# A change to a kernel

A Trainium2 kernel in raw Bass. Each change is traced through the code before it is run; then its result is given, and at the end why.

## The inputs

From the reference program:

~~~python
D_MODEL = 1024
BATCH = 1
SEQ = 256
DEPTH = 2
GRID_W = 64
CTX_LEN = 256
N_EVEN = (DEPTH + 1) // 2
N_ODD = DEPTH // 2
N_MOD = 6
A_HEAD_DIM = 64
A_WIDTH = D_MODEL // 2
A_HEADS = A_WIDTH // A_HEAD_DIM
DECAY_RANK = 64
ICLR_RANK = 64
GATE_RANK = 128
DECAY_SCALE = math.exp(-0.5)
GN_EPS = 64e-5
A_PROJ = 3 * A_WIDTH + 2 * DECAY_RANK + 2 * ICLR_RANK + GATE_RANK
A_SPLITS = (A_WIDTH, 2 * A_WIDTH, 3 * A_WIDTH,
            3 * A_WIDTH + DECAY_RANK, 3 * A_WIDTH + 2 * DECAY_RANK,
            3 * A_WIDTH + 2 * DECAY_RANK + ICLR_RANK, 3 * A_WIDTH + 2 * DECAY_RANK + 2 * ICLR_RANK)
B_WIDTH = D_MODEL // 2
B_BLOCK_DIM = 64
B_BLOCKS = B_WIDTH // B_BLOCK_DIM
CONV_W = 4
LRU_C = 8.0
EVEN_PROJ = A_PROJ + 2 * B_WIDTH
EVEN_MIX = A_WIDTH + B_WIDTH
C_QK_DIM = 64
C_V_DIM = 2 * C_QK_DIM
C_HEADS = D_MODEL // C_V_DIM
C_WIDTH = C_HEADS * C_V_DIM
Q_BLOCK = 128
ROPE_BASE = 10000.0
N_KEYS = 128
N_EXPERTS = N_KEYS * N_KEYS
PEER_HEADS = 8
PEER_QDIM = 256
~~~

The reference program's inputs, by name, type and shape:

~~~text
x: float32 [1, 256, 1024]
c: float32 [1, 1024]
ctx: float32 [1, 256, 1024]
c_ctx: float32 [1024]
w_mod: float32 [2, 1024, 6144]
b_mod: float32 [2, 6144]
even_w_in: float32 [1, 1024, 2944]
even_mu: float32 [1, 1920]
even_w_out: float32 [1, 1024, 1024]
rwkv_w0: float32 [1, 2, 512]
rwkv_w_up: float32 [1, 2, 64, 512]
rwkv_a0: float32 [1, 2, 512]
rwkv_a_up: float32 [1, 2, 64, 512]
rwkv_g_up: float32 [1, 128, 512]
rwkv_k_k: float32 [1, 512]
rwkv_k_a: float32 [1, 512]
rwkv_r_k: float32 [1, 8, 64]
rwkv_ln_w: float32 [1, 512]
rwkv_ln_b: float32 [1, 512]
lru_conv_w: float32 [1, 4, 512]
lru_conv_b: float32 [1, 512]
lru_wa: float32 [1, 2, 8, 64, 64]
lru_ba: float32 [1, 2, 512]
lru_wx: float32 [1, 2, 8, 64, 64]
lru_bx: float32 [1, 2, 512]
lru_lam: float32 [1, 2, 512]
attn_w_qkv: float32 [1, 1024, 3072]
attn_q_g: float32 [1, 64]
attn_k_g: float32 [1, 64]
attn_lam_q1: float32 [1, 64]
attn_lam_k1: float32 [1, 64]
attn_lam_q2: float32 [1, 64]
attn_lam_k2: float32 [1, 64]
attn_sub_g: float32 [1, 128]
attn_w_o: float32 [1, 1024, 1024]
peer_w_q: float32 [2, 1024, 2048]
peer_keys: float32 [2, 2, 128, 128]
peer_u: float32 [2, 16384, 1024]
peer_v: float32 [2, 16384, 1024]
~~~

## The kernel

This version passes the check below. Parts that the changes do not touch are left out, as marked.

~~~python
import math
from contextlib import ExitStack
import numpy as np
import concourse.bass as bass
from concourse import mybir
F32 = mybir.dt.float32
U32 = mybir.dt.uint32
ALU = mybir.AluOpType
ACT = mybir.ActivationFunctionType
AX = mybir.AxisListType.X
P = 128
D = 1024
# ... lines 13 to 16 left out
HEADS = 8
HD = 64
AW = HEADS * HD
# ... lines 20 to 31 left out
TOPK = 16
NKEYS = 128
# ... lines 34 to 36 left out
class Chain:
    def __init__(self, eng, sem):
        self.eng, self.sem, self.n = eng, sem, 0
    def __call__(self, ins):
        ins.then_inc(self.sem, 1)
        self.n = self.n + 1
        self.eng.wait_ge(self.sem, self.n)
class Phase:
# ... lines 45 to 50 left out
    def sb(self, name, shape, dt=F32):
        return self.stack.enter_context(self.nc.sbuf_tensor(f"{name}_{Phase.made}", shape, dt))
# ... lines 53 to 58 left out
    def __exit__(self, *why):
        if why[0] is None and self.handles:
# ... lines 61 to 63 left out
def constants():
# ... lines 65 to 81 left out
    for axis, pos in enumerate((n // 64, n % 64)):
        ang = (pos[:, None].astype(np.float32) * inv[None].astype(np.float32)).astype(np.float64)
# ... lines 84 to 86 left out
    return {
# ... lines 88 to 93 left out
        "c_iota": np.tile(np.arange(TOPK, dtype=f), (P, 1)),
        "c_rope": np.ascontiguousarray(tab.reshape(2, P, 2, 64).transpose(1, 0, 2, 3)),
    }
def modulation(nc, a, mod, scol, ones):
    RING, BANKS, SPLIT = 3, 4, 4
    with Phase(nc) as ph:
# ... lines 100 to 109 left out
        with nc.Block() as block:
# ... lines 111 to 137 left out
            def _(dve):
                step = Chain(dve, own)
# ... lines 140 to 187 left out
def row_of(mod, layer, seg, part):
    return mod[layer, seg, part * D:(part + 1) * D].partition_broadcast(P)
def normalise(nc, ident, X, tiles, mod, layer, shift, scale, hT, h):
    nt = len(tiles)
    with Phase(nc) as ph:
# ... lines 193 to 199 left out
        with nc.Block() as block:
            @block.sync
            def _(sp):
                for seg in segs:
                    for i, part in enumerate((shift, scale)):
                        sp.dma_start(bc[:, seg, i], row_of(mod, layer, seg, part)).then_inc(bc_in, 16)
            @block.scalar
            def _(act):
                for i, t in enumerate(tiles):
                    if i >= 2:
                        act.wait_ge(ss_done, i - 1)
                    nc.scalar.activation(squares[:, i % 2], X[:, t], ACT.Square, accum_out=ss[:, i:i + 1]).then_inc(ss_done, 1)
# ... lines 212 to 219 left out
            def _(dve):
                step = Chain(dve, own)
# ... lines 222 to 224 left out
                step(nc.vector.reciprocal(ss[:], ss[:]))
# ... lines 226 to 240 left out
def project_even(nc, a, ident, zT, paR, rkv, kk, low, xb, gateF, mod, scol, ones):
# ... lines 242 to 246 left out
    with Phase(nc) as ph:
# ... lines 248 to 267 left out
        with nc.Block() as block:
# ... lines 269 to 355 left out
            def _(dve):
                step = Chain(dve, own)
# ... lines 358 to 361 left out
                mod_step = Chain(dve, mod_own)
# ... lines 363 to 380 left out
                def kk_of(tile):
# ... lines 382 to 384 left out
                    step(nc.vector.tensor_reduce(ss[:, tile], sq[:].rearrange("p (h d) -> p h d", h=HEADS), AX, ALU.add))
                for c in range(IN_CHUNKS):
# ... lines 387 to 398 left out
                    if c == SCALE_AT:
                        dve.wait_ge(std_done, 1)
                        step(nc.vector.reciprocal(ss[:], ss[:]))
                        for tile in range(TILES):
                            x = kk[:, tile].rearrange("p (h d) -> p h d", h=HEADS)
                            step(nc.vector.tensor_tensor(x, x, ss[:, tile].unsqueeze(2).broadcast_to([P, HEADS, HD]), ALU.mult))
# ... lines 405 to 427 left out
def rglru(nc, a, xb, gateF, yT):
    with Phase(nc) as ph:
# ... lines 430 to 444 left out
        with nc.Block() as block:
# ... lines 446 to 459 left out
            def _(act):
                act.wait_ge(spx, 1)
                nc.scalar.activation(sp_a[:], sp_a[:], ACT.Exp, scale=-1.0).then_inc(spe, 1)
                act.wait_ge(spe, 1)
                nc.scalar.activation(sp_a[:], sp_a[:], ACT.Ln, bias=1.0).then_inc(spl, 1)
                def gates(u):
# ... lines 466 to 468 left out
                    for g in range(2):
                        nc.scalar.activation(th[:, u % 2, g], ps[:, 2 * (u % 2) + g], ACT.Tanh, scale=0.5,
                                             bias=gcol[:, g, u:u + 1]).then_inc(th_done, 1)
                gates(0)
                for u in range(8):
# ... lines 474 to 478 left out
                    nc.scalar.activation(aa[:, u], la[:, u % 2], ACT.Exp).then_inc(a_done, 1)
                    nc.scalar.activation(tn[:, u % 2, 0], la[:, u % 2], ACT.Tanh, scale=-1.0).then_inc(a_done, 1)
                    nc.scalar.activation(tn[:, u % 2, 1], la[:, u % 2], ACT.Exp, scale=2.0).then_inc(a_done, 1)
# ... lines 482 to 486 left out
            def _(dve):
                step = Chain(dve, own)
# ... lines 489 to 530 left out
def rwkv_scan(nc, a, ident, low, rkv, kk, O, KT):
    UNITS = [(0, 0), (1, 1), (0, 1), (1, 0), (0, 2), (1, 3), (0, 3), (1, 2)]
    NU = len(UNITS)
# ... lines 534 to 536 left out
    with Phase(nc) as ph:
# ... lines 538 to 548 left out
        ex = ph.sb("ex", [P, 3, AW])
# ... lines 550 to 562 left out
        X = ph.sb("X", [P, HEADS, P])
# ... lines 564 to 568 left out
        S = ph.sb("S", [P, 2, PAIRS, HD])
        S0 = ph.sb("S0", [P, PAIRS, HD])
        ps = ph.ps
        (c_in, lr_zero, state_zero, heads_zero, pre_done, lora_mm, lora_th, lw_done, na_done, sums_mm, exp_done, ends_mm, ends_done, q_done, rb_done, bn_done, kb_done, qb_done,
         tr_mm, tr_done, pool_own, dve_own, ae_mm, bf_mm, seen_done, bv_mm, bv_done, init_done, x_mm, x_done, y_mm, y_done,
         wu_mm, wu_low, wu_high, r_mm, r_done, g_mm, g_done, s0_done, s_mm, s_done, o_mm, o_done) = ph.sems(
            "c_in", "lr_zero", "state_zero", "heads_zero", "pre_done", "lora_mm", "lora_th", "lw_done", "na_done", "sums_mm", "exp_done", "ends_mm", "ends_done", "q_done", "rb_done",
            "bn_done", "kb_done", "qb_done", "tr_mm", "tr_done", "rwkv_pool", "rwkv_dve", "ae_mm", "bf_mm", "seen_done", "bv_mm", "bv_done",
            "init_done", "x_mm", "x_done", "y_mm", "y_done", "wu_mm", "wu_low", "wu_high", "r_mm", "r_done", "g_mm",
            "g_done", "s0_done", "s_mm", "s_done", "o_mm", "o_done")
# ... lines 579 to 586 left out
        with nc.Block() as block:
            @block.sync
            def _(sp):
                for dst, src in ((tri[:], a["c_tri"]), (ends_w[:], a["c_ends"]), (seen[:], a["c_seen"]), (level[:], a["c_level"]),
                                 (blocks[:], a["c_blocks"]), (k_a[:], a["rows"][:, 1]), (up[:], a["up"])):
                    sp.dma_start(dst, src).then_inc(c_in, 16)
            @block.tensor
            def _(pe):
# ... lines 595 to 608 left out
                def turn(n, part):
                    d, t = UNITS[n]
                    if 0 in part:
                        pe.wait_ge(exp_done, 3 * n + 3)
# ... lines 613 to 616 left out
                    for i in part:
                        src, ready = operands[i]
# ... lines 619 to 623 left out
                        for p in range(PAIRS):
                            m = nc.tensor.transpose(ps[:, 6 + i % 2, p * P:(p + 1) * P], src[:, p * P:(p + 1) * P], ident[:])
# ... lines 626 to 638 left out
                for n, (d, t) in enumerate(UNITS):
# ... lines 640 to 647 left out
                    for i in range(4):
                        if n >= 1 and i == 0:
                            pe.wait_ge(s_done, n)
# ... lines 651 to 722 left out
            def _(act):
# ... lines 724 to 732 left out
                def sums(n):
# ... lines 734 to 736 left out
                    nc.scalar.activation(ex[:, 0], ps[:, 6], ACT.Exp).then_inc(exp_done, 1)
                    nc.scalar.activation(ex[:, 1], ps[:, 6], ACT.Exp, scale=-1.0).then_inc(exp_done, 1)
                    act.wait_ge(sums_mm, 2 * n + 2)
                    nc.scalar.activation(ex[:, 2], ps[:, 7], ACT.Exp).then_inc(exp_done, 1)
                def turn(n, part):
                    b = n % 2
                    if 0 in part:
                        act.wait_ge(ends_mm, n + 1)
                        nc.scalar.activation(ends[:, b], ps[:, 7, 0:2 * PAIRS].rearrange("p (a b) -> p a b", b=2), ACT.Exp).then_inc(ends_done, 1)
                    for i in part:
# ... lines 747 to 782 left out
            def _(pool):
                step = Chain(pool, pool_own)
                tt = nc.gpsimd.tensor_tensor
                def prepare(n):
# ... lines 787 to 794 left out
                    step(tt(t1[:], t1[:], k_a[:], ALU.mult))
                    step(tt(t1[:], t1[:], k, ALU.mult))
                    step(tt(t1[:], k, t1[:], ALU.subtract))
                    if seen_tile[t] == n:
                        step(nc.gpsimd.tensor_copy(KT[:, t], t1[:]))
                    else:
                        step(tt(KT[:, t], KT[:, t], t1[:], ALU.add))
                    step(tt(na[:], na[:], kk[:, t], ALU.mult))
                    pool.wait_ge(exp_done, 3 * n + 3)
# ... lines 804 to 808 left out
                    tt(qt[:], kk[:, t], ex[:, 2], ALU.mult).then_inc(q_done, 1)
                    tt(rb[:], r, ex[:, 0], ALU.mult).then_inc(rb_done, 1)
                    tt(bn[:, b], na[:], ex[:, 1], ALU.mult).then_inc(bn_done, 1)
                    tt(kb[:, b], t1[:], ex[:, 1], ALU.mult).then_inc(kb_done, 1)
                    tt(qb[:, b, :, 0], split(kk[:, t]), split(ex[:, 2]), ALU.mult).then_inc(qb_done, 1)
# ... lines 814 to 827 left out
                for n in range(NU):
                    if n >= 1:
                        pool.wait_ge(wu_mm, n)
                    for x in (T, TT):
                        nc.gpsimd.tensor_copy(x[:], ident[:].unsqueeze(1).broadcast_to([P, HEADS, P])).then_inc(init_done, 1)
# ... lines 833 to 835 left out
            def _(dve):
                step = Chain(dve, dve_own)
                dve.wait_ge(c_in, 16 * 7)
                dve.wait_ge(state_zero, 1)
                for n, (d, t) in enumerate(UNITS):
# ... lines 841 to 843 left out
                    for x, src, mm in ((0, NE, ae_mm), (1, BF, bf_mm)):
                        for i in range(4):
# ... lines 846 to 848 left out
                            nc.vector.tensor_tensor(src[:, h:h + 3:2].rearrange("p h a t -> p h (a t)"),
                                                    ps[:, bank].rearrange("p (h t) -> p h t", h=2),
                                                    seen[:, d].unsqueeze(1).broadcast_to([P, 2, 2 * P]), ALU.mult).then_inc(seen_done, 1)
                    dve.wait_ge(init_done, 2 * n + 2)
                    dve.wait_ge(seen_done, 8 * n + 8)
                    for lv in range(LEVELS):
                        mask = level[:, d, lv].unsqueeze(1).broadcast_to([P, 4, P])
                        maskT = level[:, 1 - d, lv].unsqueeze(1).broadcast_to([P, 4, P])
# ... lines 857 to 867 left out
                    mid = ends[:, b, :, 0:1].broadcast_to([P, PAIRS, HD])
                    tail = ends[:, b, :, 1:2].broadcast_to([P, PAIRS, HD])
# ... lines 870 to 884 left out
                    step(nc.vector.tensor_tensor(GT, ps[:, 4].rearrange("p (a t) -> p a t", a=PAIRS),
                                                 blocks[:].unsqueeze(1).broadcast_to([P, PAIRS, P]), ALU.mult))
                    nc.vector.tensor_tensor(GT, GT, ident[:].unsqueeze(1).broadcast_to([P, PAIRS, P]), ALU.add).then_inc(g_done, 1)
# ... lines 888 to 896 left out
                    nc.vector.tensor_tensor(S[:, d], S[:, d], tail, ALU.mult).then_inc(s_done, 1)
                    dve.wait_ge(s_done, n + 1)
# ... lines 899 to 905 left out
def rwkv_finish(nc, a, ident, low, rkv, O, KT, yT):
    with Phase(nc) as ph:
# ... lines 908 to 919 left out
        wide = lambda x: stat(x).unsqueeze(2).broadcast_to([P, TILES * HEADS, HD])
        row = lambda i: rows[:, i].unsqueeze(1).broadcast_to([P, TILES, AW])
        with nc.Block() as block:
# ... lines 923 to 936 left out
            def _(pool):
                step = Chain(pool, pool_own)
# ... lines 939 to 942 left out
            def _(dve):
                step = Chain(dve, own)
                tt = nc.vector.tensor_tensor
                dve.wait_ge(th_done, 1)
                nc.vector.tensor_scalar(sg[:], sg[:], 0.5, 0.5, ALU.mult, ALU.add).then_inc(sg_done, 1)
                step(nc.vector.tensor_reduce(stat(st), heads(O[:]), AX, ALU.add))
                step(nc.vector.tensor_scalar(st[:], st[:], 1.0 / HD, None, ALU.mult))
                step(tt(heads(O[:]), heads(O[:]), wide(st), ALU.subtract))
                step(tt(sq[:], O[:], O[:], ALU.mult))
                step(nc.vector.tensor_reduce(stat(st), heads(sq[:]), AX, ALU.add))
                nc.vector.tensor_scalar(st[:], st[:], 1.0 / HD, GN_EPS, ALU.mult, ALU.add).then_inc(var_done, 1)
                dve.wait_ge(rk_done, 1)
                step(nc.vector.tensor_reduce(stat(bo), heads(KT[:]), AX, ALU.add))
                step(nc.vector.tensor_scalar(bo[:], bo[:], 0.5, None, ALU.mult))
                step(tt(heads(KT[:]), heads(rkv[:, 2]), wide(bo), ALU.mult))
                dve.wait_ge(std_done, 1)
                step(nc.vector.reciprocal(st[:], st[:]))
                step(tt(heads(O[:]), heads(O[:]), wide(st), ALU.mult))
                step(tt(O[:], O[:], row(1), ALU.mult))
                step(tt(O[:], O[:], row(2), ALU.add))
                step(tt(O[:], O[:], KT[:], ALU.add))
                dve.wait_ge(g_mm, TILES)
                for t in range(TILES):
                    tt(O[:, t], O[:, t], ps[:, t], ALU.mult).then_inc(y_done, 1)
            @block.tensor
            def _(pe):
                pe.wait_ge(sg_done, 1)
                pe.wait_ge(c_in, 32)
                for t in range(TILES):
                    nc.tensor.matmul(ps[:, t], sg[:, t * P:(t + 1) * P], g_up[:], start=True, stop=True).then_inc(g_mm, 1)
                for t in range(TILES):
                    pe.wait_ge(y_done, t + 1)
                    for c in range(4):
                        m = nc.tensor.transpose(ps[:, 4 + t, c * P:(c + 1) * P], O[:, t, c * P:(c + 1) * P], ident[:])
                    m.then_inc(tr_mm, 1)
def project_out(nc, weight, yT, X, tiles, mod, layer):
    with Phase(nc) as ph:
        w = ph.sb("w", [P, KD, D])
        gate = ph.sb("gate", [P, 2, D])
        tmp = ph.sb("tmp", [P, 2, 512])
        g_in, mm_done, ps_read, added = ph.sems("g_in", "mm_done", "ps_read", "added")
        w_in = ph.sems(*[f"wout_in{k}" for k in range(KD)])
        ps = ph.ps
        parts = [(i, t, n) for i, t in enumerate(tiles) for n in range(2)]
        HALF = len(parts) // 2
        with nc.Block() as block:
            @block.sync
            def _(sp):
                for k in range(KD):
                    sp.dma_start(w[:, k], weight[:, k]).then_inc(w_in[k], 16)
                for seg in range(2):
                    sp.dma_start(gate[:, seg], row_of(mod, layer, seg, GATE1)).then_inc(g_in, 16)
            @block.tensor
            def _(pe):
                def product(g, k):
                    i, t, n = parts[g]
                    return nc.tensor.matmul(ps[:, g], yT[:, k, i * P:(i + 1) * P], w[:, k, n * 512:(n + 1) * 512],
                                            start=(k == 0), stop=(k == KD - 1))
                for k in range(KD):
                    pe.wait_ge(w_in[k], 16)
                    for g in range(HALF):
                        m = product(g, k)
                        if k == KD - 1:
                            m.then_inc(mm_done, 1)
                for g in range(HALF, len(parts)):
                    for k in range(KD):
                        m = product(g, k)
                    m.then_inc(mm_done, 1)
            @block.vector
            def _(dve):
                dve.wait_ge(g_in, 32)
                for g, (i, t, n) in enumerate(parts):
                    cols = slice(n * 512, (n + 1) * 512)
                    dve.wait_ge(mm_done, g + 1)
                    if g >= 2:
                        dve.wait_ge(added, g - 1)
                    nc.vector.tensor_tensor(tmp[:, g % 2], ps[:, g], gate[:, t // 2, cols], ALU.mult).then_inc(ps_read, 1)
                    dve.wait_ge(ps_read, g + 1)
                    nc.vector.tensor_tensor(X[:, t, cols], X[:, t, cols], tmp[:, g % 2], ALU.add).then_inc(added, 1)
def peer_experts(nc, a, layer, ident, tiles, h, hT, scores, X, mod):
# ... lines 1023 to 1029 stand in the diff
    with Phase(nc) as ph:
        ring = ph.sb("ring", [P, RING, 2 * D])
        diag = ph.sb("diag", [P, DIAGS, P])
        hcur = ph.sb("hcur", [P, D])
        gate = ph.sb("gate", [P, 2, D])
        sums = ph.sb("sums", [P, D])
        iota = ph.sb("iota", [P, TOPK])
        sc = ph.sb("sc", [P, 2, NKEYS])
        val = ph.sb("val", [P, 2, TOPK])
        at = ph.sb("at", [P, 2, TOPK], U32)
        cand = ph.sb("cand", [P, TOPK, TOPK])
        best = ph.sb("best", [P, TOPK])
        pos = ph.sb("pos", [P, TOPK], U32)
        hl = ph.sb("hl", [P, 2, TOPK], U32)
        hot = ph.sb("hot", [P, 2, TOPK, TOPK])
        sel = ph.sb("sel", [P, 2, TOPK])
        nmax = ph.sb("nmax", [P, 1])
        ex = ph.sb("ex", [P, TOPK])
        total = ph.sb("total", [P, 1])
        experts = ph.sb("experts", [P, NU + 1, TOPK], U32)
        weights = ph.sb("weights", [P, NU + 1, TOPK])
        wcur = ph.sb("wcur", [P, TOPK])
        dots = ph.sb("dots", [P, TOPK])
        gel = ph.sb("gel", [P, TOPK])
        w_q = ph.sb("w_q", [P, 2, KD, P])
        keys = ph.sb("keys", [P, 2, NKEYS])
        qT = ph.sb("qT", [P, 2, N])
        q_bank, s_bank = lambda m: ph.ps[:, 2 + m, 0:N], lambda m: ph.ps[:, 4 + m, 0:N]
        ps = ph.ps
        k_in, wq0_in, wq1_in, q_mm, q_done, s_mm, s_done = ph.sems("k_in", "wq0_in", "wq1_in", "q_mm", "q_done", "s_mm", "s_done")
        wq_in = (wq0_in, wq1_in)
        first_tile = lambda head: 1 if isinstance(head, int) and head == 0 else 0
        q1_mm, q1_done, s1_mm, s1_done = ph.sems("q1_mm", "q1_done", "s1_mm", "s1_done")
        (c_in, routed, max_done, exp_done, dot_done, gelu_done, diag_done, mm_done, out_done, h_ready, added, route_own, unit_own,
         tile_own, pad_done) = ph.sems(
            "c_in", "routed", "max_done", "exp_done", "dot_done", "gelu_done", "diag_done", "mm_done", "out_done", "h_ready", "added",
            "route_own", "unit_own", "tile_own", "pad_done")
        row_in = ph.sems(*[f"row_in{i}" for i in range(RING)])
        with nc.Block() as block:
            @block.sync
            def _(sp):
                for m in range(2):
                    sp.dma_start(w_q[:, m], a["w_q"][layer, m]).then_inc(wq_in[m], 16)
                sp.dma_start(keys[:], a["keys"][:, layer]).then_inc(k_in, 16)
                sp.dma_start(iota[:], a["c_iota"]).then_inc(c_in, 16)
                for seg in range(2):
                    sp.dma_start(gate[:, seg], row_of(mod, layer, seg, GATE2)).then_inc(c_in, 16)
                for c in range(2, 2 * HEADS):
                    sp.wait_ge(q_mm, c - 1)
                    sp.dma_start(w_q[:, c % 2], a["w_q"][layer, c]).then_inc(wq_in[c % 2], 16)
            @block.gpsimd
            def _(pool):
                for n in range(NU):
                    pool.wait_ge(routed, n + 1)
                    for j in range(TOPK):
                        s = n * TOPK + j
                        if s >= RING:
                            pool.wait_ge(mm_done, DIAGS + s - RING + 1)
                        nc.gpsimd.indirect_dma_start(
                            ring[:, s % RING], None, uv, bass.IndirectOffsetOnAxis(ap=experts[:, n, j:j + 1], axis=0)
                        ).then_inc(row_in[s % RING], 16)
            @block.scalar
            def _(act):
                by_head = scores[:, 0:HEADS * NT].rearrange("p (t h) s n -> p t h s n", h=HEADS)
                def copy_query(head, m):
                    c = head * 2 + m
                    act.wait_ge(q_mm, c + 1)
                    if not (isinstance(head, int) and head == 0):
                        act.wait_ge(s_mm, c - 1)
                    t0 = first_tile(head)
                    nc.scalar.activation(qT[:, m, t0 * P:N], q_bank(m)[:, t0 * P:N], ACT.Copy).then_inc(q_done, 1)
                def copy_scores(head, m):
                    act.wait_ge(s_mm, head * 2 + m + 1)
                    t0 = first_tile(head)
                    nc.scalar.activation(by_head[:, t0:NT, bass.ds(head, 1), m],
# ... lines 1105 to 1113 stand in the diff
                            copy_scores(head, SCORE_AT.index(j - 1))
                        act.wait_ge(dot_done, n * TOPK + j + 1)
                        nc.scalar.activation(gel[:, j:j + 1], dots[:, j:j + 1], ACT.Gelu_apprx_tanh).then_inc(gelu_done, 1)
                def next_h(i):
                    nc.scalar.activation(hcur[:].unsqueeze(1), h[:, bass.ds(i, 1)], ACT.Copy).then_inc(h_ready, 1)
                def tile_end(i, last=False):
                    if not last:
                        act.wait_ge(dot_done, (i + 1) * (HEADS * TOPK))
                        next_h(i + 1)
                    act.wait_ge(mm_done, (i + 1) * (HEADS * TOPK) + DIAGS)
                    if not (isinstance(i, int) and i == 0):
                        act.wait_ge(added, i)
                    nc.scalar.activation(sums[:].rearrange("p (c n) -> p c n", c=2), ps[:, 0:2], ACT.Copy).then_inc(out_done, 1)
                act.wait_ge(q1_mm, 1)
                nc.scalar.activation(qT[:, :, 0:P], ps[:, 6, 0:2 * P].rearrange("p (m t) -> p m t", m=2), ACT.Copy).then_inc(q1_done, 1)
                act.wait_ge(s1_mm, 1)
                nc.scalar.activation(sc[:], ps[:, 7, 0:2 * P].rearrange("p (m n) -> p m n", m=2), ACT.Copy).then_inc(s1_done, 1)
                next_h(0)
                for head in range(AHEAD):
                    for m in range(2):
                        copy_query(head, m)
                    for m in range(2):
                        copy_scores(head, m)
                act.wait_ge(max_done, 1)
                nc.scalar.activation(ex[:], best[:], ACT.Exp, bias=nmax[:], accum_out=total[:]).then_inc(exp_done, 1)
                with act.Fori(0, HEADS - AHEAD) as n:
                    unit(n, n + AHEAD)
                with act.Fori(HEADS - AHEAD, HEADS) as n:
                    unit(n, None)
                tile_end(0)
                if NT > 2:
                    with act.Fori(1, NT - 1) as t:
                        with act.Fori(0, HEADS) as hd:
                            unit(t * HEADS + hd, None)
                        tile_end(t)
                with act.Fori((NT - 1) * HEADS, NU) as n:
                    unit(n, None)
                tile_end(NT - 1, last=True)
            @block.tensor
            def _(pe):
                def query(head, m):
                    pe.wait_ge(wq_in[m], head * 16 + 16)
                    if not (isinstance(head, int) and head == 0):
                        pe.wait_ge(q_done, head * 2 + m - 1)
                    cols = slice(first_tile(head) * P, N)
                    for k in range(KD):
                        i = nc.tensor.matmul(q_bank(m)[:, cols], w_q[:, m, k], hT[:, k, cols], start=(k == 0), stop=(k == KD - 1))
                    i.then_inc(q_mm, 1)
                def score(head, m):
                    pe.wait_ge(q_done, head * 2 + m + 1)
                    if not (isinstance(head, int) and head == 0):
                        pe.wait_ge(s_done, head * 2 + m - 1)
                    for t in range(first_tile(head), NT):
                        i = nc.tensor.matmul(s_bank(m)[:, t * P:(t + 1) * P], qT[:, m, t * P:(t + 1) * P], keys[:, m],
                                             start=True, stop=True)
                    i.then_inc(s_mm, 1)
                def unit(n, first, last, head=None):
                    for j in range(TOPK):
                        if head is not None and j in QUERY_AT:
                            query(head, QUERY_AT.index(j))
                        if head is not None and j in SCORE_AT:
                            score(head, SCORE_AT.index(j))
                        pe.wait_ge(diag_done, n * TOPK + j + 1)
                        for c in range(2):
                            m = nc.tensor.matmul(ps[:, c], diag[:, j % DIAGS], ring[:, j % RING, D + 512 * c:D + 512 * c + 512],
                                                 start=(first and j == 0), stop=(last and j == TOPK - 1), skip_group_check=True)
                        m.then_inc(mm_done, 1)
                pe.wait_ge(pad_done, 1)
                nc.tensor.matmul(ps[:, 6, 0:P], ident[:], ident[:], start=True, stop=True).then_inc(mm_done, DIAGS)
                for m in range(2):
                    pe.wait_ge(wq_in[m], 16)
                    for k in range(KD):
                        i = nc.tensor.matmul(ps[:, 6, m * P:(m + 1) * P], w_q[:, m, k], hT[:, k, 0:P], start=(k == 0), stop=(k == KD - 1))
                i.then_inc(q1_mm, 1)
                pe.wait_ge(k_in, 16)
                pe.wait_ge(q1_done, 1)
                for m in range(2):
                    i = nc.tensor.matmul(ps[:, 7, m * P:(m + 1) * P], qT[:, m, 0:P], keys[:, m], start=True, stop=True)
                i.then_inc(s1_mm, 1)
                for head in range(AHEAD):
                    query(head, 0)
                    query(head, 1)
                    score(head, 0)
                    score(head, 1)
                unit(0, True, False, AHEAD)
                with pe.Fori(1, HEADS - AHEAD) as hd:
                    unit(hd, False, False, hd + AHEAD)
                for hd in range(HEADS - AHEAD, HEADS):
                    unit(hd, False, hd == HEADS - 1)
                with pe.Fori(1, NT) as t:
                    pe.wait_ge(out_done, t)
                    unit(t * HEADS, True, False)
                    with pe.Fori(1, HEADS - 1) as hd:
                        unit(t * HEADS + hd, False, False)
                    unit(t * HEADS + HEADS - 1, False, True)
# ... lines 1209 to 1246 stand in the diff
                    nc.vector.tensor_scalar(diag[:, j % DIAGS], ident[:], gel[:, j:j + 1], wcur[:, j:j + 1],
                                            ALU.mult, ALU.mult).then_inc(diag_done, 1)
# ... lines 1249 to 1257 stand in the diff
                    for j in range(TOPK):
                        dve.wait_ge(row_in[j % RING], (n * (TOPK // RING) + j // RING + 1) * 16)
                        u = ring[:, j % RING, 0:D]
                        nc.vector.tensor_tensor_reduce(u, u, hcur[:], 1.0, 0.0, ALU.mult, ALU.add,
# ... lines 1262 to 1269 stand in the diff
                    dve.wait_ge(out_done, i + 1)
                    tstep(tt(sums[:], sums[:], gate[:, tiles[i] // 2], ALU.mult))
                    tt(X[:, tiles[i]], X[:, tiles[i]], sums[:], ALU.add).then_inc(added, 1)
                for i in range(NT):
                    with dve.Fori(0, HEADS - 1) as hd:
                        unit(i, i * HEADS + hd, hd * 2 + 4 if i == 0 else None)
                    if i >= 1:
                        add(i - 1)
                    unit(i, i * HEADS + HEADS - 1)
                add(NT - 1)
def attention_qkv(nc, a, zT, qk, v):
    RING, G = 3, 2 * HEADS
    GROUPS = (slice(0, 2), slice(2, 6))
    parts = [(c, t) for c in range(6) for t in (range(TILES) if c >= 2 else (2, 3))]
    with Phase(nc) as ph:
        wring = ph.sb("wring", [P, RING, KD, 512])
        gain = ph.sb("gain", [P, 2, HD])
        rope = ph.sb("rope", [P, 2, 2, HD])
        t1 = ph.sb("t1", [P, D])
        t2 = ph.sb("t2", [P, D])
        ss = ph.sb("ss", [P, 6, G])
        ps = ph.ps
        c_in, mm_done, ev_done, mean_done, std_done, own = ph.sems("c_in", "mm_done", "ev_done", "mean_done", "std_done", "qkv_dve")
        w_in = ph.sems(*[f"wqkv_in{i}" for i in range(RING)])
        last_of = {c: max(i for i, p in enumerate(parts) if p[0] == c) for c in range(6)}
        with nc.Block() as block:
            @block.sync
            def _(sp):
                sp.dma_start(gain[:], a["qk_g"]).then_inc(c_in, 16)
                sp.dma_start(rope[:], a["c_rope"]).then_inc(c_in, 16)
                for c in range(6):
                    if c >= RING:
                        sp.wait_ge(mm_done, last_of[c - RING] + 1)
                    sp.dma_start(wring[:, c % RING], a["w_qkv"][c]).then_inc(w_in[c % RING], 16)
            @block.tensor
            def _(pe):
                for i, (c, t) in enumerate(parts):
                    pe.wait_ge(w_in[c % RING], 16 * (c // RING + 1))
                    if i >= 8:
                        pe.wait_ge(ev_done, i - 7)
                    for k in range(KD):
                        m = nc.tensor.matmul(ps[:, i % 8], zT[:, k, t * P:(t + 1) * P], wring[:, c % RING, k],
                                             start=(k == 0), stop=(k == KD - 1))
                    m.then_inc(mm_done, 1)
            @block.scalar
            def _(act):
                for i, (c, t) in enumerate(parts):
                    half = slice(512 * (c % 2), 512 * (c % 2) + 512)
                    dst = v[:, t, half] if c >= 4 else qk[:, 2 + t, half] if c >= 2 else qk[:, t - 2, half]
                    act.wait_ge(mm_done, i + 1)
                    nc.scalar.activation(dst, ps[:, i % 8], ACT.Copy).then_inc(ev_done, 1)
                    if i in (last_of[2], last_of[3] + 2):
                        g = 0 if i == last_of[2] else 1
                        act.wait_ge(mean_done, g + 1)
                        nc.scalar.activation(ss[:, GROUPS[g]], ss[:, GROUPS[g]], ACT.Sqrt).then_inc(std_done, 1)
            @block.vector
            def _(dve):
                step = Chain(dve, own)
                tt = nc.vector.tensor_tensor
                grp = lambda x: x.rearrange("p (g d) -> p g d", g=G)
                dve.wait_ge(c_in, 32)
                for i in range(6):
                    if i in (0, 2):
                        g = i // 2
                        group = GROUPS[g]
                        dve.wait_ge(ev_done, last_of[2 * g + 1] + 1)
                        for j in range(group.start, group.stop):
                            step(tt(t1[:], qk[:, j], qk[:, j], ALU.mult))
                            step(nc.vector.tensor_reduce(ss[:, j], grp(t1[:]), AX, ALU.add))
                        nc.vector.tensor_scalar(ss[:, group], ss[:, group], 1.0 / HD, RMS_EPS, ALU.mult, ALU.add).then_inc(mean_done, 1)
                        dve.wait_ge(std_done, g + 1)
                        step(nc.vector.reciprocal(ss[:, group], ss[:, group]))
                    x = grp(qk[:, i])
                    step(tt(x, x, ss[:, i].unsqueeze(2).broadcast_to([P, G, HD]), ALU.mult))
                    step(tt(x, x, gain[:, 0 if i < 2 else 1].unsqueeze(1).broadcast_to([P, G, HD]), ALU.mult))
                    if i < 2 or i >= 4:
                        tab = rope[:, i % 2]
                        step(tt(grp(t1[:]), x, tab[:, 0].unsqueeze(1).broadcast_to([P, G, HD]), ALU.mult))
                        for s in range(2):
                            for ax in range(2):
                                pick = lambda y, e: y.rearrange("p (g a h r) -> p g a h r", g=G, a=2, h=2)[:, :, ax, e]
                                step(tt(pick(t2[:], s), pick(qk[:, i], 1 - s),
                                        tab[:, 1, 32 * ax + 16 * s:32 * ax + 16 * s + 16].unsqueeze(1).broadcast_to([P, G, 16]), ALU.mult))
                        step(tt(qk[:, i], t1[:], t2[:], ALU.add))
def attention(nc, a, ident, qk, v, oT):
    NU = 2 * HEADS
    SCALE = HD ** -0.5
    with Phase(nc) as ph:
# ... lines 1358 to 1365 left out
        nmax = ph.sb("nmax", [P, 2, 2])
# ... lines 1367 to 1373 left out
        c_in, q_zero, ls_done, lam_exp, tr_mm, tr_done, s_mm, max_done, exp_done, a_done, at_mm, at_done, pv_mm, o_done, var_done, std_done, on_done, ot_mm, ot_done, own = ph.sems(
            "c_in", "q_zero", "ls_done", "lam_exp", "tr_mm", "tr_done", "s_mm", "max_done", "exp_done", "a_done", "at_mm", "at_done",
            "pv_mm", "o_done", "var_done", "std_done", "on_done", "ot_mm", "ot_done", "att_dve")
        blocks = [(i, h) for h in range(HEADS) for i in range(2)] + [(i, h) for h in range(HEADS) for i in range(2, 6)]
        with nc.Block() as block:
# ... lines 1379 to 1383 left out
            def _(pe):
                def scores(u):
                    h, t = u // 2, u % 2
                    if u >= 2:
                        pe.wait_ge(exp_done, 2 * (u - 1))
# ... lines 1389 to 1399 left out
                def values(u):
# ... lines 1401 to 1408 left out
                scores(0)
                for u in range(NU):
                    if u + 1 < NU:
                        scores(u + 1)
                    if u >= 1:
                        values(u - 1)
# ... lines 1415 to 1420 left out
                values(NU - 1)
# ... lines 1422 to 1427 left out
            def _(act):
                act.wait_ge(ls_done, 1)
                nc.scalar.activation(ls[:], ls[:], ACT.Exp).then_inc(lam_exp, 1)
# ... lines 1431 to 1440 left out
                def softmax(u):
                    if u >= 2:
                        act.wait_ge(a_done, u - 1)
                    for m in range(2):
                        act.wait_ge(max_done, 2 * u + m + 1)
                        nc.scalar.activation(E[:, u % 2, m], ps[:, 2 * (u % 2) + m], ACT.Exp, scale=SCALE,
                                             bias=nmax[:, u % 2, m:m + 1], accum_out=tot[:, u % 2, m:m + 1]).then_inc(exp_done, 1)
# ... lines 1448 to 1466 left out
            def _(dve):
                step = Chain(dve, own)
                tt = nc.vector.tensor_tensor
                dve.wait_ge(c_in, 32)
                step(tt(lp[:], lams[:, 0:4:2], lams[:, 1:4:2], ALU.mult))
                nc.vector.tensor_reduce(ls[:], lp[:], AX, ALU.add).then_inc(ls_done, 1)
                dve.wait_ge(lam_exp, 1)
                step(tt(nlam[:], ls[:, 1:2], ls[:, 0:1], ALU.subtract))
                step(nc.vector.tensor_scalar(nlam[:], nlam[:], -LAM_INIT, None, ALU.add))
                def maxima(u):
                    for m in range(2):
                        nm = nmax[:, u % 2, m:m + 1]
                        dve.wait_ge(s_mm, 2 * u + m + 1)
                        step(nc.vector.tensor_reduce(nm, ps[:, 2 * (u % 2) + m], AX, ALU.max))
                        nc.vector.tensor_scalar(nm, nm, -SCALE, None, ALU.mult).then_inc(max_done, 1)
# ... lines 1482 to 1485 left out
                for u in range(NU):
# ... lines 1487 to 1489 left out
                    dve.wait_ge(exp_done, 2 * u + 2)
                    if u >= 2:
                        dve.wait_ge(at_mm, u - 1)
                    step(nc.vector.reciprocal(tot[:, b], tot[:, b]))
                    step(tt(tot[:, b, 1:2], tot[:, b, 1:2], nlam[:], ALU.mult))
# ... lines 1495 to 1501 left out
                flat = lambda x: x[:].rearrange("p t h d -> p (t h) d")
                step(tt(sq[:], o[:], o[:], ALU.mult))
                step(nc.vector.tensor_reduce(ss[:], flat(sq), AX, ALU.add))
                nc.vector.tensor_scalar(ss[:], ss[:], 1.0 / P, RMS_EPS, ALU.mult, ALU.add).then_inc(var_done, 1)
                dve.wait_ge(std_done, 1)
                step(nc.vector.reciprocal(ss[:], ss[:]))
                step(nc.vector.tensor_scalar(ss[:], ss[:], 1.0 - LAM_INIT, None, ALU.mult))
                step(tt(flat(o), flat(o), ss[:].unsqueeze(2).broadcast_to([P, 2 * HEADS, P]), ALU.mult))
                tt(flat(o), flat(o), sub_g[:].unsqueeze(1).broadcast_to([P, 2 * HEADS, P]), ALU.mult).then_inc(on_done, 1)
def build(nc, a, out):
    mod = nc.dram_tensor("modulation_rows", [2, 2, 6 * D], F32, kind="Internal").ap()
    with ExitStack() as ctx:
        def sb(stack, name, shape):
            return stack.enter_context(nc.sbuf_tensor(name, shape, F32))
        ident = sb(ctx, "ident", [P, P])
        X = sb(ctx, "X", [P, TILES, D])
# ... lines 1518 to 1522 left out
        with ExitStack() as layer:
            yT = sb(layer, "yT", [P, KD, TOK])
            low = sb(layer, "low", [P, 3, TOK])
            with ExitStack() as mixer:
                rkv = sb(mixer, "rkv", [P, 3, TILES, AW])
                kk = sb(mixer, "kk", [P, TILES, AW])
                with ExitStack() as part:
                    paR = sb(part, "paR", [P, 12, TOK])
                    xb = sb(part, "xb", [P, 4, TOK])
                    gateF = sb(part, "gateF", [P, 4, TOK])
                    with ExitStack() as inner:
                        zT = sb(inner, "zT", [P, KD, TOK])
                        with nc.sbuf_tensor("z", [P, TILES, D], F32) as z:
# ... lines 1536 to 1544 left out
        with ExitStack() as layer:
# ... lines 1546 to 1548 left out
            with ExitStack() as part:
                zT = sb(part, "zT1", [P, KD, TOK])
# ... lines 1551 to 1577 left out
def peer(nc, a, layer, ident, tiles, X, mod):
    nt = len(tiles)
    with ExitStack() as ctx:
        h = ctx.enter_context(nc.sbuf_tensor(f"h{layer}", [P, nt, D], F32))
        scores = ctx.enter_context(nc.sbuf_tensor(f"scores{layer}", [P, nt * HEADS + 1, 2, NKEYS], F32))
        hT = ctx.enter_context(nc.sbuf_tensor(f"hT{layer}", [P, KD, nt * P], F32))
        normalise(nc, ident, X, tiles, mod, layer, SHIFT2, SCALE2, hT, h)
        peer_experts(nc, a, layer, ident, tiles, h, hT, scores, X, mod)
def arrays(v):
# ... lines 1587 to 1590 left out
    rep = lambda x: c(np.broadcast_to(x, (P, *x.shape)))
    blocks = np.zeros((P, 2, 4, 2, P), np.float32)
    for g, w in enumerate((v["lru_wa"][0], v["lru_wx"][0])):
        for b in range(8):
            at = (b % 2) * HD
            blocks[at:at + HD, :, b // 2, g, at:at + HD] = w[:, b].transpose(1, 0, 2)
# ... lines 1597 to 1637 left out
~~~

## The check

Each version is built for the chip and then run in the instruction-level simulator with its race detector on. The run must end, and the outputs must be finite and agree with the reference within bounds. A version can fail by a data race, a semaphore race, a deadlock, NaN or inf, wrong values, a read of memory that it has not written, or a refusal by the build. The simulator fills memory that was never written with NaN and refuses most reads of bytes that still belong to an earlier tile. The race detector takes semaphore waits and drains, with what follows from them, as order. Queue order serves between TensorE's matmuls and transposes, except in the row-tile case below; on another engine it does not order a compute instruction's write after an earlier compute instruction's read, whatever the distance. It also counts as data races, when nothing orders them, two engines on one PSUM bank and 32-partition quadrant, reads included; two matmuls from different row tiles of one tiling mode into one bank and quadrant; and two Pool instructions in which different Q7 cores both read or both write the same 16 partitions, the cores being counted from each operand's start partition. A wait on an engine's compute instruction covers its earlier compute instructions. Most reads of SBUF or PSUM bytes last written under another tensor's name are refused, padding included.

## Change 1, to the kernel above

~~~diff
--- before.py
+++ after.py
@@ -1023,7 +1023,7 @@
     RING, DIAGS, AHEAD = 8, 4, 2
     NT = len(tiles)
     N = NT * P
-    QUERY_AT, SCORE_AT = (0, 8), (4, 12)
+    QUERY_AT, SCORE_AT, EXP_AT = (0, 8), (4, 12), 8
     NU = len(tiles) * HEADS
     LOW = -3.0e38
     uv = a[f"uv{layer}"]
@@ -1105,9 +1105,10 @@
                                          s_bank(m)[:, t0 * P:N].rearrange("p (t h n) -> p t h n", t=NT - t0, h=1),
                                          ACT.Copy).then_inc(s_done, 1)
                 def unit(n, head):
-                    act.wait_ge(max_done, n + 2)
-                    nc.scalar.activation(ex[:], best[:], ACT.Exp, bias=nmax[:], accum_out=total[:]).then_inc(exp_done, 1)
                     for j in range(TOPK):
+                        if j == EXP_AT:
+                            act.wait_ge(max_done, n + 2)
+                            nc.scalar.activation(ex[:], best[:], ACT.Exp, bias=nmax[:], accum_out=total[:]).then_inc(exp_done, 1)
                         if head is not None and j - 1 in QUERY_AT:
                             copy_query(head, QUERY_AT.index(j - 1))
                         if head is not None and j - 1 in SCORE_AT:
@@ -1209,38 +1210,49 @@
             @block.vector
             def _(dve):
                 tt = nc.vector.tensor_tensor
-                def route(n, scored=None):
-                    dve.sem_clear(route_own)
-                    step = Chain(dve, route_own)
-                    if scored is not None:
-                        dve.wait_ge(s_done, scored)
-                    def top16(values, where, src):
-                        step(nc.vector.max(values[:, 0:8], src))
-                        step(nc.vector.max_index(where[:, 0:8], values[:, 0:8], src))
-                        step(nc.vector.match_replace(src, values[:, 0:8], src, LOW))
-                        step(nc.vector.max(values[:, 8:16], src))
-                        step(nc.vector.max_index(where[:, 8:16], values[:, 8:16], src))
-                    if isinstance(n, int) and n == 0:
-                        dve.wait_ge(s1_done, 1)
-                    else:
-                        step(nc.vector.tensor_copy(sc[:].unsqueeze(1), scores[:, bass.ds(n, 1)]))
-                    for m in range(2):
-                        top16(val[:, m], at[:, m], sc[:, m])
-                    step(tt(cand[:], val[:, 0].unsqueeze(2).broadcast_to([P, TOPK, TOPK]),
-                            val[:, 1].unsqueeze(1).broadcast_to([P, TOPK, TOPK]), ALU.add))
-                    top16(best[:], pos[:], cand[:].rearrange("p i j -> p (i j)"))
-                    nc.vector.tensor_scalar(nmax[:], best[:, 0:1], -1.0, None, ALU.mult).then_inc(max_done, 1)
-                    step(nc.vector.tensor_scalar(hl[:, 0], pos[:], 4, None, ALU.logical_shift_right))
-                    step(nc.vector.tensor_scalar(hl[:, 1], pos[:], TOPK - 1, None, ALU.bitwise_and))
-                    step(tt(hot[:], hl[:].unsqueeze(3).broadcast_to([P, 2, TOPK, TOPK]),
-                            iota[:].unsqueeze(1).unsqueeze(1).broadcast_to([P, 2, TOPK, TOPK]), ALU.is_equal))
-                    step(tt(hot[:], hot[:], at[:].unsqueeze(2).broadcast_to([P, 2, TOPK, TOPK]), ALU.mult))
-                    step(nc.vector.tensor_reduce(sel[:], hot[:], AX, ALU.add))
-                    nc.vector.scalar_tensor_tensor(experts[:, bass.ds(n, 1)], sel[:, 0:1], float(NKEYS), sel[:, 1:2],
-                                                   ALU.mult, ALU.add).then_inc(routed, 1)
-                    dve.wait_ge(exp_done, n + 1)
-                    step(nc.vector.reciprocal(total[:], total[:]))
-                    step(nc.vector.tensor_scalar(weights[:, bass.ds(n, 1)], ex[:].unsqueeze(1), total[:], None, ALU.mult))
+                def top8(step, values, where, src, lo):
+                    step(nc.vector.max(values[:, lo:lo + 8], src))
+                    step(nc.vector.max_index(where[:, lo:lo + 8], values[:, lo:lo + 8], src))
+                def route_part(step, n, part, scored=None):
+                    flat = cand[:].rearrange("p i j -> p (i j)")
+                    if part == 0:
+                        if scored is not None:
+                            dve.wait_ge(s_done, scored)
+                        if isinstance(n, int) and n == 0:
+                            dve.wait_ge(s1_done, 1)
+                        else:
+                            step(nc.vector.tensor_copy(sc[:].unsqueeze(1), scores[:, bass.ds(n, 1)]))
+                        top8(step, val[:, 0], at[:, 0], sc[:, 0], 0)
+                    if part == 1:
+                        step(nc.vector.match_replace(sc[:, 0], val[:, 0, 0:8], sc[:, 0], LOW))
+                        top8(step, val[:, 0], at[:, 0], sc[:, 0], 8)
+                    if part == 2:
+                        top8(step, val[:, 1], at[:, 1], sc[:, 1], 0)
+                        step(nc.vector.match_replace(sc[:, 1], val[:, 1, 0:8], sc[:, 1], LOW))
+                    if part == 3:
+                        top8(step, val[:, 1], at[:, 1], sc[:, 1], 8)
+                        step(tt(cand[:], val[:, 0].unsqueeze(2).broadcast_to([P, TOPK, TOPK]),
+                                val[:, 1].unsqueeze(1).broadcast_to([P, TOPK, TOPK]), ALU.add))
+                    if part == 4:
+                        top8(step, best, pos, flat, 0)
+                        step(nc.vector.match_replace(flat, best[:, 0:8], flat, LOW))
+                    if part == 5:
+                        top8(step, best, pos, flat, 8)
+                        nc.vector.tensor_scalar(nmax[:], best[:, 0:1], -1.0, None, ALU.mult).then_inc(max_done, 1)
+                        step(nc.vector.tensor_scalar(hl[:, 0], pos[:], 4, None, ALU.logical_shift_right))
+                        step(nc.vector.tensor_scalar(hl[:, 1], pos[:], TOPK - 1, None, ALU.bitwise_and))
+                    if part == 6:
+                        step(tt(hot[:], hl[:].unsqueeze(3).broadcast_to([P, 2, TOPK, TOPK]),
+                                iota[:].unsqueeze(1).unsqueeze(1).broadcast_to([P, 2, TOPK, TOPK]), ALU.is_equal))
+                        step(tt(hot[:], hot[:], at[:].unsqueeze(2).broadcast_to([P, 2, TOPK, TOPK]), ALU.mult))
+                        step(nc.vector.tensor_reduce(sel[:], hot[:], AX, ALU.add))
+                    if part == 7:
+                        nc.vector.scalar_tensor_tensor(experts[:, bass.ds(n, 1)], sel[:, 0:1], float(NKEYS), sel[:, 1:2],
+                                                       ALU.mult, ALU.add).then_inc(routed, 1)
+                    if part == 9:
+                        dve.wait_ge(exp_done, n + 1)
+                        step(nc.vector.reciprocal(total[:], total[:]))
+                        step(nc.vector.tensor_scalar(weights[:, bass.ds(n, 1)], ex[:].unsqueeze(1), total[:], None, ALU.mult))
                 def make_diag(n, j):
                     dve.wait_ge(gelu_done, n * TOPK + j + 1)
                     dve.wait_ge(mm_done, n * TOPK + j + 1)
@@ -1249,9 +1261,13 @@
                 nc.vector.memset(scores[:, NU], 0.0).then_inc(pad_done, 1)
                 dve.wait_ge(pad_done, 1)
                 dve.wait_ge(c_in, 48)
-                route(0)
+                dve.sem_clear(route_own)
+                first = Chain(dve, route_own)
+                for part in range(TOPK):
+                    route_part(first, 0, part)
                 def unit(i, n, scored=None):
-                    route(n + 1, scored)
+                    dve.sem_clear(route_own)
+                    step = Chain(dve, route_own)
                     nc.vector.tensor_copy(wcur[:].unsqueeze(1), weights[:, bass.ds(n, 1)]).then_inc(unit_own, 1)
                     dve.wait_ge(unit_own, n + 1)
                     dve.wait_ge(h_ready, i + 1)
@@ -1262,8 +1278,10 @@
                                                        dots[:, j:j + 1]).then_inc(dot_done, 1)
                         if j >= 2:
                             make_diag(n, j - 2)
+                        route_part(step, n + 1, j, scored)
                     make_diag(n, TOPK - 2)
                     make_diag(n, TOPK - 1)
+                    dve.wait_ge(diag_done, n * TOPK + TOPK)
                 def add(i):
                     dve.sem_clear(tile_own)
                     tstep = Chain(dve, tile_own)
~~~

### Trace

1. The diff, in order.
- A name `EXP_AT = 8` is added.
- In the scalar `unit`, the wait on `max_done` and the Exp (reads `best`, `nmax`; writes `ex`, `total`; increments `exp_done`) move from before the j loop to j == 8.
- In the vector block, `route` becomes `top8` plus `route_part` with parts 0 to 7 and 9. It uses `sc`, `val`, `at`, `cand`, `best`, `pos`, `nmax`, `hl`, `hot`, `sel`, `experts`, `weights` and semaphores `s_done`, `s1_done`, `max_done`, `routed`, `exp_done`, `route_own`.
- The prologue clears `route_own` and runs 16 parts for n = 0.
- The vector `unit` clears `route_own`, makes a Chain, copies `wcur`, and calls `route_part(step, n + 1, j, scored)` in each j. It ends with a new wait, `dve.wait_ge(diag_done, n * TOPK + TOPK)`.

2. Is any routing operation lost or reordered? For half 0: max, index (part 0), replace, max, index (part 1). For half 1: max, index, replace (part 2), max, index, then `cand` (part 3). `best` follows in parts 4 and 5, then `nmax` and the two `hl` lines. Part 6 makes `hot` and `sel`, part 7 `experts`, part 9 `weights`. Part 8 and parts 10 to 15 are empty. All sixteen j values occur, so nothing is dropped. `best` and `pos` are passed as tensors and sliced as `values[:, lo:lo + 8]`, giving [P, 8]; `val[:, 0, 0:8]` is [P, 8] too. Operands and dtypes are those of the removed lines.

3. Prologue counts. Part 0 waits `s1_done` 1, from the scalar copy into `sc`. Part 5 raises `max_done` to 1 and part 7 `routed` to 1. Scalar waits `max_done` 1 before its first Exp, giving `exp_done` 1. Part 9 waits `exp_done` n + 1 = 1. The scalar work before that Exp is `next_h(0)` and query and score copies, the copies fed by TensorE from `hT`, weights and `pad_done`; none needs `exp_done`. The circle is open.

4. Unit 0 by hand. Vector reads `weights[:, 0]`, whose write was waited for in part 9. At j = 0 it waits for a row, makes a dot (`dot_done` 1), then part 0 for n = 1 waits `s_done` 4. Heads 0 and 1 are copied before the first Exp, giving exactly 4. At j = 5 it runs `make_diag(0, 3)`, needing `gelu_done` 4 and `mm_done` 4; the padding increment alone is 4. Part 5 then gives `max_done` 2. Scalar does gelu 0 to 7 without the Exp, then at j = 8 waits `max_done` 0 + 2 = 2. Vector at j = 9 runs `make_diag(0, 7)`, needing `gelu_done` 8, then waits `exp_done` 2. Does scalar need something vector makes only after j = 9? Before the Exp, scalar wants `dot_done` 1 to 8 and `max_done` 2, all made by vector's j = 7. No cycle there.

5. Can query and score work at j = 8 or 9 close a cycle? TensorE `query(head, 1)` at j = 8 waits `q_done` 2·head, satisfied by the previous head. TensorE `score(head, 1)` at j = 12 waits `q_done` 2·head + 2, from the scalar copy at j = 9, now after the Exp. That Exp's own wait needs only vector's j = 5, whose diagonal needs matmuls up to the previous unit. The scalar copy at j = 9 also waits `s_mm` 2·head, which `score(head - 1, 1)` supplied in the unit before. The chain ends.

6. Middle trip, n = 5 in tile 0: `scored` = 5·2 + 4 = 14, head 6's second copy, done by scalar in unit 4 at j = 13 (head 4 + 2 = 6). hd = 6 waits 16, the final value. The next unit, n = 7, has `scored` None and reads `scores[:, 8]`, tile 1 head 0; the wait for 16 already covers every score copy.

7. Last trip, n = NU - 1: part 0 copies `scores[:, NU]`, the zeroed pad. `experts` and `weights` have NU + 1 rows. Vector makes `max_done` NU + 1; scalar waits n + 2 = NU + 1 and makes `exp_done` NU + 1; part 9 waits the same. Every index is in bounds.

8. Shared routing buffers. Can the next Exp overwrite `ex` or `total` while vector reads them? The weights instruction is a `step`, waited for in part 9, and the next `max_done` is a unit later. Can vector rewrite `best` or `nmax` under the Exp? Part 4 of the next unit follows the `exp_done` wait of this one. Part 5's `nmax` increments `max_done` and has no own wait, but its input `best` was waited for, and the next rewrite follows many chain waits. Part 7's unwaited read of `sel` precedes part 9's waited steps, so the next part 6 is ordered.

9. `wcur` is the place where the old chain of route steps gave the order. Unit n's last diagonals, `make_diag(n, 14)` and `make_diag(n, 15)`, read `wcur`; the next unit now starts almost at once with the copy into `wcur`. Queue order does not cover that write after read. The new wait gives it: after unit 0, `diag_done` is 16 and the wait is for 16; after n = 5 it is 96 and 96. Only vector increments it, once per diagonal.

10. `dots` and `gel`. Vector rewrites `dots[:, j]` in the next unit after `make_diag` waited for the gelu that read it. Scalar rewrites `gel[:, j]` after the next unit's dot, which follows the completed diagonals. Both stay ordered without the early Exp wait. `diag` slot reuse keeps its `mm_done` wait: n·16 + j + 1, less 4 of padding, is matmul s - 4 complete.

11. `route_own` clears. Every increment on it comes from a `step` that waits at once; the last before a clear is in part 9. Diagonals and dots use other semaphores. No increment is pending at the clear, and only vector touches the semaphore. Chain counts restart in each unit, so loop bodies repeat the same constants.

12. Gathers and tile ends. Pool needs `routed` n + 2 for unit n + 1, made at j = 7 of unit n; vector's rows 8 to 15 of unit n depend only on earlier matmuls and `routed` n + 1. At a tile end, scalar does `next_h` after `dot_done` 128(i + 1), and `added` i comes from `add(i - 1)`, placed before tile i's last unit. In the next tile vector needs gelu 0 at j = 2, after scalar's `tile_end`, which needs only the finished tile's dots, its matmuls and `added` i. No circle.

13. Weighing: the interleaving keeps counts and values. The riskiest new access is the `wcur` copy right after the previous unit's diagonals, closed by `dve.wait_ge(diag_done, n * TOPK + TOPK)`. The moved Exp is closed by `max_done` at j = 5 against its use at j = 8. No fault was found, so a pass is forecast.

Verdict before the run: it passes the check (chance of passing: 93 in 100).

### Result

The version passed the check. It also gave the right result on a Trainium2 chip.

## Why change 1 passed

A near version failed with a data race:

~~~text
RaceCondition: Single-core race (core 0)
WRITE(wcur_10) without proper synchronization with prior op READ(wcur_10) which is DVE instruction #922, but this WRITE is only synchronized with DVE instructions through #921.
[cut]
~~~

From that version to this one:

~~~diff
--- before.py
+++ after.py
@@ -1282,4 +1282,5 @@
                     make_diag(n, TOPK - 2)
                     make_diag(n, TOPK - 1)
+                    dve.wait_ge(diag_done, n * TOPK + TOPK)
                 def add(i):
                     dve.sem_clear(tile_own)
~~~

The easiest place to break is `wcur`. `make_diag(n, TOPK - 2)` and `make_diag(n, TOPK - 1)` read `wcur[:, j:j + 1]`, and the next `unit` overwrites `wcur` with its `tensor_copy`. In the old code `route(n + 1, scored)` stood between them. Each of its `step` calls waits for its own instruction, and a wait on an engine's compute instruction covers its earlier compute instructions. The change spreads that routing over the j loop, so this order goes. A `sem_clear` does not replace it.

The added `dve.wait_ge(diag_done, n * TOPK + TOPK)` restores it. Each diagonal increments `diag_done` once, so unit 0 waits for 16 and n = 5 for 96. Both equal all diagonals issued so far.

The near version lacks only that line. Its message names a WRITE of `wcur_10` against a READ by DVE instruction #922, with order only through #921. The message does not name the source lines, but the printed code writes `wcur` only in the unit's `tensor_copy` and reads it only in `make_diag`, so the writer is the next unit's copy and the reader a diagonal. The `gelu_done` wait of `make_diag(n, TOPK - 1)` orders the copy only through the dot of j = 15. The diagonals 13, 14 and 15 come after that dot, and 13 is the first of them.

The deciding rule is the check's: queue order on an engine other than TensorE does not order a compute instruction's write after an earlier compute instruction's read. The Trainium skill's VectorE page reports measured stale data for same-engine read-after-write, not for this direction. This version also gave the right result on a chip; the near version on a chip is not run.

The trace in hindsight. Step 9 decided it: it found the `wcur` write after the diagonals' reads, noted that the old route steps had given the order, and closed it with 16 against 16 and 96 against 96. The recounts agree: `s_done` 4 for unit 0, 14 for n = 5 and 16 for hd = 6; `max_done` 2 for the unit 0 Exp; and `mm_done` 4 from padding for diagonal 3. The pass settles, for the check, the doubts of steps 4, 5 and 12 about a circle through the later Exp, and those of steps 8, 10 and 11 about buffer reuse and the `route_own` clear. No deciding step rested on left-out lines.

To carry over. When a block of self-waiting steps is moved from the start of a Vector loop body into its inner loop, check which reads at the end of one trip it had ordered before the first write of the next, and that a wait that covers them all, or an explicit drain, now does so.
